# A change to a kernel

A Trainium2 kernel in Tile for eight cores. Each change is traced through the code before it is run; then its result is given, and at the end why.

## The inputs

From the reference program:

~~~python
D_MODEL = 1024
BATCH = 1
SEQ = 2048
DEPTH = 2
CHUNK = 64
Q_BLOCK = 128
CONV_K = 4
EPS = 1e-6
GLA_HEADS = 4
GLA_DK = 64
GLA_DV = 128
GLA_QK = GLA_HEADS * GLA_DK
GLA_WIDTH = GLA_HEADS * GLA_DV
GLA_GATE_RANK = 16
GLA_GATE_TEMP = 16.0
DIFF_HEADS = 4
DIFF_DH = 64
DIFF_DV = 2 * DIFF_DH
DIFF_QK = DIFF_HEADS * 2 * DIFF_DH
DIFF_WIDTH = DIFF_HEADS * DIFF_DV
MIX_WIDTH = GLA_WIDTH + DIFF_WIDTH
GLA_CONV_WIDTH = 2 * GLA_QK + GLA_WIDTH
SPLIT_SIZES = (GLA_QK, GLA_QK, GLA_WIDTH, GLA_GATE_RANK, GLA_WIDTH,
               DIFF_QK, DIFF_QK, DIFF_WIDTH, DIFF_WIDTH)
IN_WIDTH = 2 * GLA_QK + 2 * GLA_WIDTH + GLA_GATE_RANK + 2 * DIFF_QK + 2 * DIFF_WIDTH
kernel_name = "hybrid_gla_diffattn_adaln_trunk"
_drawn_inputs = setup_float32
def setup_float32(seed: int = 0) -> dict:
    key = jax.random.key(0)
    ks = jax.random.split(key, 18)
    f32 = jnp.float32
    L, D = DEPTH, D_MODEL
    n = lambda k, s, sc: (jax.random.normal(k, s, f32) * sc)
    return {
        "x": n(ks[0], (BATCH, SEQ, D), 1.0),
        "c": n(ks[1], (BATCH, D), 1.0),
        "w_ada": n(ks[2], (L, D, 3 * D), 0.5 * D ** -0.5),
        "b_ada": n(ks[3], (L, 3 * D), 0.02),
        "norm_g": 1.0 + n(ks[4], (L, D), 0.02),
        "w_in": n(ks[5], (L, D, IN_WIDTH), D ** -0.5),
        "conv_w": n(ks[6], (L, CONV_K, GLA_CONV_WIDTH), CONV_K ** -0.5),
        "w_gk": n(ks[7], (L, GLA_GATE_RANK, GLA_QK), GLA_GATE_RANK ** -0.5),
        "b_gk": n(ks[8], (L, GLA_QK), 0.1),
        "gla_norm_g": 1.0 + n(ks[9], (L, GLA_DV), 0.02),
        "qn_g": 1.0 + n(ks[10], (L, DIFF_DH), 0.02),
        "kn_g": 1.0 + n(ks[11], (L, DIFF_DH), 0.02),
        "lam_q1": n(ks[12], (L, DIFF_DH), 0.1),
        "lam_k1": n(ks[13], (L, DIFF_DH), 0.1),
        "lam_q2": n(ks[14], (L, DIFF_DH), 0.1),
        "lam_k2": n(ks[15], (L, DIFF_DH), 0.1),
        "diff_norm_g": 1.0 + n(ks[16], (L, DIFF_DV), 0.02),
        "w_out": n(ks[17], (L, MIX_WIDTH, D), MIX_WIDTH ** -0.5),
    }
def setup_float32(seed=0):
    import zlib
    import numpy as np
    out = dict(_drawn_inputs(seed))
    spreads = {}
    factors = {'b_ada': 2.755,
     'norm_g': 8.0,
     'w_gk': 3.956,
     'b_gk': 8.0,
     'gla_norm_g': 8.0,
     'qn_g': 8.0,
     'kn_g': 8.0,
     'lam_q1': 8.0,
     'lam_k1': 8.0,
     'lam_q2': 8.0,
     'lam_k2': 8.0,
     'diff_norm_g': 8.0}
    for name, (base, spread) in spreads.items():
        noise = np.random.default_rng([zlib.crc32(name.encode()), seed]).standard_normal(out[name].shape)
        drawn = base * np.exp(spread * noise) if base else spread * noise
        out[name] = __import__('jax').numpy.asarray(drawn.astype(out[name].dtype))
    for name, factor in factors.items():
        out[name] = (out[name] * factor).astype(out[name].dtype)
    return out
def setup_inputs():
    return {k: jnp.asarray(v).astype(jnp.bfloat16) for k, v in setup_float32(0).items()}
~~~

## The kernel

This version passes the check below. Parts that the changes do not touch are left out, as marked.

~~~python
import math
import numpy as np
import concourse.bass as bass
from concourse import mybir
from concourse.libnrt import PhysicalAddress, get_dma_mask_from_physical, logical_to_physical_core_id
F32, BF16, F16 = mybir.dt.float32, mybir.dt.bfloat16, mybir.dt.float16
AF = mybir.ActivationFunctionType
OP = mybir.AluOpType
AX = mybir.AxisListType
EPS = 1e-6
# ... lines 11 to 50 stand in the diff
def input_shard_spec():
    eight = ("core_a", "core_b", "hbm")
    return {
        "x": (None, eight, None),
        "w_ada": (None, None, eight),
        "b_ada": (None, eight),
    }
def _tables():
    ident = np.eye(128, dtype=np.float32)
    t = np.arange(128)
    same = (t[:, None] // 64) == (t[None, :] // 64)
    suf = (same & (t[:, None] > t[None, :])).astype(np.float32)
    chunk = np.zeros((128, 2), np.float32)
    chunk[:64, 0] = 1
    chunk[64:, 1] = 1
    common = np.concatenate([ident, suf, chunk], axis=1)
    per = np.zeros((8, 128, 256 + 8), np.float32)
    for r in range(8):
        s = r % 2
        for half in range(2):
            last = 64 * (2 * s + half + 1)
            per[r, half, last:256] = -1e30
            per[r, 64 + half, last:256] = -1e30
        per[r, :, 256 + 0:256 + r] = 1.0
    ind = np.zeros((128, 128), np.float32)
    for b in (0, 64):
        ind[b, :64] = 1
        ind[b + 1, 64:] = 1
    return common, per, ind
def kernel(tc, ins, outs):
    nc = tc.nc
    V, A, P, T = nc.vector, nc.scalar, nc.gpsimd, nc.tensor
    common_np, per_np, ind_np = _tables()
    common_d = nc.inline_tensor(common_np, name="common_tab")
    per_d = nc.inline_tensor(per_np, name="percore_tab")
    ind_d = nc.inline_tensor(ind_np, name="ind_tab")
    from contextlib import ExitStack
    with ExitStack() as es:
        pool = lambda n, b, **k: es.enter_context(tc.sbuf_pool(name=n, bufs=b, **k))
# ... lines 90 to 92 left out
        wk = pool("wk", 2)
        sm = pool("sm", 4)
        psM = es.enter_context(tc.psum_pool(name="psM", bufs=8))
        es.enter_context(tc.manual_schedule(engines={mybir.EngineType.PE, mybir.EngineType.SP, mybir.EngineType.DVE, mybir.EngineType.Activation, mybir.EngineType.Pool}))
# ... lines 97 to 182 left out
        def mod_g1(l):
            mf = mods[l][0]
            g1 = cst.tile([128, 8], F32, name=f"g1_{l}")
            V.scalar_tensor_tensor(g1[:], mf[:, 8:16], 1.0, ngT[:, l, :], op0=OP.add, op1=OP.mult)
            g16 = cst.tile([128, 8], F16, name=f"g16_{l}")
            V.tensor_copy(g16[:], mf[:, 16:24])
            mods[l][1], gate16[l] = g1, g16
        xf = lay.tile([128, 2, 1024], F32, name="xf")
        def norm_sq(src, a, halves=1):
# ... lines 192 to 194 left out
            for h in range(halves):
                A.activation(junk[:, h * w:(h + 1) * w], src[:, a, h * w:(h + 1) * w], AF.Square, accum_out=ss[:, h:h + 1])
# ... lines 197 to 201 left out
        def norm_xn(src, a, rs):
            xn = wk.tile([128, 1024], F16, name="xn", tag=f"P{a}")
            V.tensor_scalar(xn[:], src[:, a, :], rs[:], None, op0=OP.mult)
# ... lines 205 to 210 left out
        def hT_evac(eng, dst, src, k, mods_l):
            mf, g1 = mods_l
            if eng == "ACT":
                A.activation(dst, src, AF.Identity, scale=g1[:, k:k + 1], bias=mf[:, k:k + 1])
            else:
                V.tensor_scalar(dst, src, g1[:, k:k + 1], mf[:, k:k + 1], op0=OP.mult, op1=OP.add)
# ... lines 217 to 237 left out
        mod_g1(0)
# ... lines 239 to 250 left out
        def op(eng, dur, fn, deps=(), acq=(), rel=(), alt=0.0):
            o = dict(eng=eng, dur=dur, fn=fn, deps=[d for d in deps if d is not None], acq=acq, rel=rel, n=len(ops), alt=alt)
            ops.append(o)
            return o
# ... lines 255 to 277 left out
        def scaled(e, dst, src, g):
            if e == "ACT":
                return A.activation(dst, src, AF.Identity, scale=g)
            return V.tensor_scalar(dst, src, g, None, op0=OP.mult)
        def copy(e, dst, src):
            if e == "ACT":
                return A.copy(dst, src)
            return V.tensor_copy(dst, src)
# ... lines 286 to 290 left out
        prev = {}
        def layer(l):
# ... lines 293 to 297 left out
            qkn = lambda ci: lt_("kn" if ci == DK else "qn", [128, 2, 512])
# ... lines 299 to 301 left out
            use = lambda ci, k, o: prev.setdefault(("use", l, ci, k), []).append(o) or o
            H = b["hops"]
            war = prev.get("yt", [])
            def f_ones():
                P.memset(lt_("glrT", [17, 256])[:], 1.0)
            o_ones = op("Pool", 0.3, f_ones, [H[0]])
# ... lines 308 to 317 left out
            def qk(ci, a):
# ... lines 319 to 328 left out
                    V.tensor_reduce(x["ss"][:], x["sq"][:].rearrange("p (g d) -> p g d", d=64), axis=AX.X, op=OP.add)
                def f_rs():
                    x["rs"] = sm.tile([128, 8], F32, name="rs8")
                    rsqrt(x["rs"][:], x["ss"][:], 1.0 / 64, EPS)
                def f_n():
                    pv = x["ps"].rearrange("p (g d) -> p g d", d=64)
                    rb = x["rs"][:].unsqueeze(2).broadcast_to([128, 8, 64])
                    V.tensor_tensor(qkn(ci)[:, a, :].rearrange("p (g d) -> p g d", d=64), pv, rb, op=OP.mult)
                def f_t():
                    x["pt"] = psm(F16)
                    for h in range(4):
                        T.transpose(x["pt"][:, T128(h)], qkn(ci)[:, a, T128(h)], ident16[:])
                s = op("ACT", 0.48, f_sq, [p], acq=["t2k"])
                s = op("DVE", 0.6, f_red, [s], rel=["t2k"])
                s = op("Pool", 1.9, f_rs, [s])
                s = op("DVE", 0.6, f_n, [s], rel=[slot])
                s = op("PE", 0.25, f_t, [s], acq=["psM"])
                if isk:
                    e1 = op(ANY, 0.6, lambda e: scaled(e, mine()[:, :, 0, T128(a)], v4(x["pt"][:]), kgT[:, l:l + 1]), [s] + war, alt=0.48)
                    sends.append(op(ANY, 0.6, lambda e: scaled(e, mine()[:, :, 1, T128(a)], v4(x["pt"][:]), kgT[:, l:l + 1]), [e1], rel=["psM"], alt=0.48))
                else:
                    sends.append(op(ANY, 0.35, lambda e: copy(e, mine()[:, :, a, 256:384], v4(x["pt"][:])), [s] + war, rel=["psM"], alt=0.48))
            def vproj(a):
                x = {}
                get = lambda: alloc(x, "ps", lambda: psm()[:])
                p = proj2(DV, a, get, [], ["psM"])
                e1 = op(ANY, 0.6, lambda e: copy(e, mine()[:, :, 0, 384 + a * 128:512 + a * 128], v4(x["ps"])), [p] + war, alt=0.48)
                sends.append(op(ANY, 0.6, lambda e: copy(e, mine()[:, :, 1, 384 + a * 128:512 + a * 128], v4(x["ps"])), [e1], rel=["psM"], alt=0.48))
            for a in range(2):
                qk(DK, a)
                qk(DQ, a)
            for a in range(2):
                vproj(a)
            def xchg(key, shape, tag, src, stream, kw, dt=F16, sl=None):
                def f():
                    t = lt_(key, shape, dt, tag)
                    dst = t[:] if sl is None else t[:, sl]
                    with tc.collective(replica_groups=GROUPS, shared_outs=[dst], sems=1, stream=stream) as cc:
                        (recv,) = cc.sems
# ... lines 368 to 378 stand in the diff
            E = lambda: b["E"]
            us = []
            def uproj(c2):
                x = {}
                def f(cc_):
                    ps = alloc(x, "ps", psm)
                    ct = c2 * 2 + cc_
                    wt = win[GQK] if ct < 4 else win[GV]
                    for k in range(8):
                        T.matmul(ps[:, cc_ * 256:(cc_ + 1) * 256], lhsT=wt[:, k, T128(ct % 4)], rhs=hT()[:, :, k, :], start=(k == 0), stop=(k == 7))
                wci = GQK if c2 < 2 else GV
                p = use(wci, 1, op("PE", MM * 4, lambda: f(0), [H[0], H[1], W(wci, 0), W(wci)], acq=["psM"]))
                p = use(wci, 1, op("PE", MM * 4, lambda: f(1), [p]))
                us.append(op(ANY, 0.6, lambda e: copy(e, uT()[:, c2 * 2:c2 * 2 + 2, 3:259], x["ps"][:].rearrange("p (c t) -> p c t", c=2)),
                             [p] + prev.get("mixT", []), rel=["psM"], alt=0.48))
            for c2 in range(4):
                uproj(c2)
            def f_halo():
                t = lt_("halo_s", [128, 8, 3])
                V.memset(lt_("halo", [128, 9, 24])[:, 0, :], 0.0)
# ... lines 399 to 405 stand in the diff
            aux = lambda: lt_("aux", [128, 2560], F32, "mine")
            def ld_wout(k0, k1):
                return nc.sync.dma_start(out=alloc(b, "wo", lambda: wp.tile([128, 8, 1024], BF16, name="wout", tag="wout"))[:, k0:k1],
                                         in_=ins["w_out"][l].rearrange("(k p) c -> p k c", p=128)[:, k0:k1])
            def ld_wada(k0, k1):
                wada[1] = aux()[:, 1024:2560].bitcast(BF16).rearrange("p (k c) -> p k c", k=8)
                return nc.sync.dma_start(out=wada[1][:, k0:k1], in_=ins["w_ada"][1].rearrange("(k p) c -> p k c", p=128)[:, k0:k1])
            def landed(o):
                return op("NET", 0.3, None, [o])
            o_wo = [landed(op("DMA", 1.6, lambda k=k: ld_wout(k, k + 2), prev.get("outs", []) or [H[0]])) for k in range(0, 8, 2)]
            if l == 0:
                o_wada = landed(op("DMA", 2.4, lambda: ld_wada(0, 8), [a_e]))
            dgs = []
            def dgop(j, t):
                def f():
                    dg = lt_("dg", [128, 4, 8, 128], BF16, "dgr")
                    P.tensor_tensor(dg[:, j, t * 4:(t + 1) * 4], ident16[:].unsqueeze(1).broadcast_to([128, 4, 128]),
                                    cw[:, l * 32 + j * 8 + t * 4:l * 32 + j * 8 + t * 4 + 4].unsqueeze(2).broadcast_to([128, 4, 128]), op=OP.mult)
                return op("Pool", 1.0, f, prev.get("sin", []))
            dgs = [[dgop(j, t) for j in range(4)] for t in range(2)]
            def f_lam1():
                b["lt"] = sm.tile([128, 2, 64], F32, name="lt", bufs=1)
                b["ld"] = sm.tile([128, 2], F32, name="ld")
                for j in range(2):
                    V.tensor_tensor(b["lt"][:, j, :], gts[f"lam_q{j + 1}"][:, l, :], gts[f"lam_k{j + 1}"][:, l, :], op=OP.mult)
                V.tensor_reduce(b["ld"][:], b["lt"][:], axis=AX.X, op=OP.add)
            def f_lam2():
                b["le"] = sm.tile([128, 2], F32, name="le")
                A.activation(b["le"][:], b["ld"][:], AF.Exp)
            def f_lam3():
                b["nlam"] = cst.tile([128, 1], F32, name=f"nlam{l}")
                V.tensor_scalar(b["nlam"][:], b["le"][:, 1:2], b["le"][:, 0:1], lam_init, op0=OP.subtract, op1=OP.subtract)
            pgate = [H[0], b.get("parr")]
            o_lam = op("DVE", 0.5, f_lam1, pgate)
            o_lam = op("ACT", 0.1, f_lam2, [o_lam])
            o_lam = op("DVE", 0.13, f_lam3, [o_lam])
            if l == 0:
                def f_mask():
                    V.tensor_copy(maskb[:], percore[:, 0:256])
                    V.tensor_copy(ind[:], indf[:])
                o_mask = op("DVE", 0.35, f_mask, pgate)
                prev["mask"] = o_mask
# ... lines 448 to 482 left out
            o_ls = op("DVE", 0.6, f_ls, [p] + prev.get("sin", []), rel=["psM", "t2k"])
# ... lines 484 to 487 left out
            o_acum = op("Pool", 0.6, f_acum, [o_an])
            def silu2(y, out, p):
# ... lines 490 to 493 left out
                return op("DVE", 0.6, lambda: V.scalar_tensor_tensor(out(), y["e"][:], 1.0, y["ps"][:], op0=OP.add, op1=OP.mult), [e], rel=["t2k", "psM"])
            def conv(y, mms):
                y["ps"] = psm()
                for o, uf, df, w in mms:
                    for j in range(4):
                        u, d = uT()[:, uf[0], uf[1] + j:uf[1] + j + w], b["dg"][:, j, df, :]
                        T.matmul(y["ps"][:, o:o + w], lhsT=d if w == 256 else u, rhs=u if w == 256 else d, start=(j == 0), stop=(j == 3))
            yq, yk, yv = {}, {}, [{}, {}]
            p = op("PE", 0.9, lambda: conv(yq, [(ct * 256, (ct, 0), ct, 256) for ct in range(2)]), [o_h] + dgs[0], acq=["psM"])
            o_q = silu2(yq, lambda: lt_("qT", [128, 2, 256])[:].rearrange("p a c -> p (a c)"), p)
            p = op("PE", 0.9, lambda: conv(yk, [(a * 256 + ct * 128, (2 + ct, a * 128), 2 + ct, 128) for a in range(2) for ct in range(2)]),
                   [o_h] + dgs[0], acq=["psM"])
            o_ks = silu2(yk, lambda: lt_("ks", [128, 2, 256])[:].rearrange("p a c -> p (a c)"), p)
            o_kd = op("DVE", 0.35, lambda: V.tensor_tensor(lt_("kd", [128, 2, 256])[:], b["ks"][:], b["dec"][:], op=OP.mult), [o_ks, o_dec])
            o_v = []
            for a in range(2):
                p = op("PE", 0.9, lambda a=a: conv(yv[a], [(ct * 128, (4 + ct, a * 128), 4 + ct, 128) for ct in range(4)]), [o_h] + dgs[1], acq=["psM"])
                o_v.append(silu2(yv[a], lambda a=a: lt_("vv", [128, 2, 512])[:, a, :], p))
            o_st = None
            for n in range(4):
                def f_mm(n=n):
                    a, c = divmod(n, 2)
                    ps = x["st", n] = psm()
                    for pp in range(2):
                        for hh in range(2):
                            h = pp * 2 + hh
                            T.matmul(ps[hh * 64:(hh + 1) * 64, T128(pp)], lhsT=b["kd"][c * 64:(c + 1) * 64, a, h * 64:(h + 1) * 64],
                                     rhs=b["vv"][c * 64:(c + 1) * 64, a, T128(h)], start=True, stop=True)
                def f_st(n=n):
                    st = lt_("st", [128, 2, 4, 128], F32)
                    for pp in range(2):
                        u_ = x["st", n][:, T128(pp)]
                        if n == 0:
                            V.tensor_copy(st[:, pp, 0, :], u_)
                        else:
                            V.scalar_tensor_tensor(st[:, pp, n, :], st[:, pp, n - 1, :], b["an"][:, pp, n:n + 1], u_, op0=OP.mult, op1=OP.add)
                p = op("PE", 0.25, f_mm, [o_kd, o_v[n // 2]], acq=["psM"])
                o_st = op("DVE", 0.55, f_st, [p, o_an, o_st], rel=["psM"])
            def f_gs():
                gs = lt_("gs", [128, 258], F32, "ks")
                V.tensor_copy(gs[:, 0:256].rearrange("p (a f) -> p a f", a=2), b["st"][:, :, 3, :])
# ... lines 535 to 541 stand in the diff
                V.tensor_scalar(af[:], gr[:, :, 256:258], -1.0, None, op0=OP.add)
                V.tensor_tensor(af[:], af[:], msk.unsqueeze(2).broadcast_to([128, 8, 2]), op=OP.mult)
                V.tensor_scalar(af[:], af[:], 1.0, None, op0=OP.add)
                V.memset(wr[:, 6, :], 1.0)
                for r in range(5, -1, -1):
                    V.tensor_tensor(wr[:, r, :], wr[:, r + 1, :], af[:, r + 1, :], op=OP.mult)
                V.tensor_tensor(wr[:, 0:7], wr[:, 0:7], msk[:, 0:7].unsqueeze(2).broadcast_to([128, 7, 2]), op=OP.mult)
            o_wr = op("DVE", 1.6, f_wr, [a_s])
            sin = lambda pp: lt_(f"sin{pp}", [128, 128], F32, ("ls", "sin1")[pp])
            def f_sin0(r):
                u_ = b["gr"][:, r, 0:128]
                if r == 0:
                    b["sgate"] = P.tensor_scalar(sin(0)[:], u_, b["wr"][:, r, 0:1], None, op0=OP.mult)
                else:
                    tp = sm.tile([128, 128], F32, name="tp", bufs=1)
                    P.tensor_scalar(tp[:], u_, b["wr"][:, r, 0:1], None, op0=OP.mult)
                    P.tensor_tensor(sin(0)[:], sin(0)[:], tp[:], op=OP.add)
            def f_sin1(r0, r1):
                for r in range(r0, r1):
                    u_ = b["gr"][:, r, 128:256]
                    if r == 0:
                        V.tensor_scalar(sin(1)[:], u_, b["wr"][:, r, 1:2], None, op0=OP.mult)
                    else:
                        V.scalar_tensor_tensor(sin(1)[:], u_, b["wr"][:, r, 1:2], sin(1)[:], op0=OP.mult, op1=OP.add)
            p0 = p1 = o_wr
            for r in range(7):
                p0 = op("Pool", 0.57 if r == 0 else 1.15, lambda r=r: f_sin0(r), [p0])
                if r == 0:
                    p_g = p0
            for r0, r1 in ((0, 2), (2, 4), (4, 7)):
                p1 = op("DVE", 0.4 * (r1 - r0), lambda r0=r0, r1=r1: f_sin1(r0, r1), [p1])
            prev["sin"] = [p0, p1]
            def f_s16(pp):
                s16 = lt_("s16", [128, 2, 4, 128], F16, "vv")
                for n in range(4):
                    V.scalar_tensor_tensor(s16[:, pp, n, :], sin(pp)[:], b["acum"][:, pp, n:n + 1], b["st"][:, pp, n, :], op0=OP.mult, op1=OP.add)
            o_s16 = [op("DVE", 1.1, lambda pp=pp: f_s16(pp), [(p0, p1)[pp]]) for pp in range(2)]
            o_G = {}
            def gproj(bi, a):
                y = {}
                ci = (GZ, DZ)[bi]
                p = proj2(ci, a, lambda: alloc(y, "ps", psm)[:], [], ["psM"])
                def f_e():
                    y["e"] = wk.tile([128, 512], F32, name="sile", tag="t2k", bufs=3)
                    A.activation(y["e"][:], y["ps"][:], AF.Tanh, scale=0.5)
                def f_z():
                    V.scalar_tensor_tensor(lt_("G", [128, 2, 2, 512])[:, bi, a, :], y["e"][:], 1.0, y["ps"][:], op0=OP.add, op1=OP.mult)
                p = op("ACT", 0.48, f_e, [p], acq=["t2k"])
                o_G[bi, a] = op("DVE", 0.6, f_z, [p], rel=["t2k", "psM"])
            for bi in range(2):
                for a in range(2):
                    gproj(bi, a)
            def f_gb(hlf):
                ps = x["gb", hlf] = psm()
                for j in range(4):
                    tt = hlf * 4 + j
                    T.matmul(ps[:, T128(j)], lhsT=gate16[l][:, tt:tt + 1].broadcast_to([128, 128]), rhs=ident16[:], start=True, stop=True)
            o_gb = []
            for hlf in range(2):
                p = op("PE", 0.27, lambda hlf=hlf: f_gb(hlf), [a_e], acq=["psM"])
                o_gb.append(op(ANY, 0.6, lambda e, hlf=hlf: copy(e, aux()[:, hlf * 512:(hlf + 1) * 512], x["gb", hlf][:]), [p], rel=["psM"], alt=0.48))
            if l == 0:
                def f_add1():
                    mod_add(1, x["m1"])
                    return madd[1]
                def f_mod1():
                    x["m1"] = psm()
                    mod_mm(1, x["m1"])
                p = op("PE", 0.8, f_mod1, [o_wada], acq=["psM"])
                p = op("DVE", 0.1, f_add1, [p], rel=["psM"])
# ... lines 612 to 618 stand in the diff
            def mix_T(bi, a, deps):
                y = {}
                def f():
                    y["pt"] = psm(F16)
                    for h in range(4):
                        T.transpose(y["pt"][:, T128(h)], mix()[:, bi, a, T128(h)], ident16[:])
                p = op("PE", 0.25, f, deps, acq=["psM"])
                o_mT[bi, a] = op(ANY, 0.6, lambda e: scaled(e, mixT()[:, a, bi * 4:bi * 4 + 4, :], v4(y["pt"][:]), ogT[:, bi, l:l + 1]), [p], rel=["psM"], alt=0.48)
            def gla_out(a, hh):
                y = {}
                def f_o():
                    y["ps"] = psm()
                    for pp in range(2):
                        for c in range(2):
                            T.matmul(y["ps"][c * 64:(c + 1) * 64, T128(pp)],
                                     lhsT=b["qT"][hh * 64:(hh + 1) * 64, pp, a * 128 + c * 64:a * 128 + (c + 1) * 64],
                                     rhs=b["s16"][hh * 64:(hh + 1) * 64, pp, a * 2 + c, :], start=True, stop=True)
                def f_sq():
                    sq = wk.tile([128, 128], F16, name="sqo", bufs=1)
                    y["ss"] = sm.tile([128, 2], F32, name="ss4")
                    for pp in range(2):
                        A.activation(sq[:], y["ps"][:, T128(pp)], AF.Square, accum_out=y["ss"][:, pp:pp + 1])
                def f_rs():
                    y["rs"] = sm.tile([128, 2], F32, name="rs4")
                    rsqrt(y["rs"][:], y["ss"][:], 1.0 / 128, 4096.0 * EPS)
                def f_mix():
                    for pp in range(2):
                        h = pp * 2 + hh
                        V.scalar_tensor_tensor(mix()[:, 0, a, T128(h)], y["ps"][:, T128(pp)], y["rs"][:, pp:pp + 1], b["G"][:, 0, a, T128(h)], op0=OP.mult, op1=OP.mult)
                p = op("PE", 0.25, f_o, o_s16 + [o_q], acq=["psM"])
                p = op("ACT", 0.55, f_sq, [p])
                p = op("Pool", 0.85, f_rs, [p])
                return op("DVE", 0.53, f_mix, [p, o_G[0, a]], rel=["psM"])
            for a in range(2):
                mix_T(0, a, [gla_out(a, hh) for hh in range(2)])
            tl_ = {}
            last_s = last_ev = None
            osend = lambda: lt_("osend", [128, 8, 128], F16, "qn")
            o_os = []
            last_av = None
            for i in TILE_ORDER:
# ... lines 660 to 664 left out
                for q in range(0, nk, 512):
# ... lines 666 to 677 left out
                    last_s = op("PE", MM * w / 512 + (0.13 if q + w == nk else 0.0), f_s, [a_e, last_s, prev.get("mask")], acq=["psM", "psM"])
                    for m in range(2):
# ... lines 680 to 688 left out
                        last_ev = op("DVE", (0.07 if q == 0 else 0.13) + w / 960, f_ev, [last_s, last_ev], acq=["nS"] if q % 1024 == 0 else [], rel=["psM"])
                        evs[m].append(last_ev)
                for m in range(2):
# ... lines 692 to 701 left out
                    if npc == 2:
                        e = op("Pool", 0.15, lambda m=m, d=d: P.tensor_tensor(d["lt", m][:, 0:1], d["lt", m][:, 0:1], d["lt", m][:, 1:2], op=OP.add), [e])
# ... lines 704 to 712 left out
                    P.tensor_tensor(d["el"][:], d["l"][0], d["l"][0], op=OP.mult)
                    P.tensor_scalar(d["el"][:], d["el"][:], EPS, None, op0=OP.mult)
                o_D = op("DVE", 0.45, f_D, o_ex + [o_lam], acq=["D"])
                o_el = op("Pool", 0.35, f_el, [o_ex[0]])
                nb = nk // 128
                for b4 in range(0, nb, 4):
                    n4 = min(4, nb - b4)
                    y = {}
                    first, end = b4 == 0, b4 + 4 >= nb
                    def f_c(b4=b4, n4=n4, y=y, d=d):
                        y["pa"] = psm()
                        for j in range(n4):
                            bb = b4 + j
                            T.matmul(y["pa"][:, T128(j)], lhsT=d["P"][0][:, T128(bb)], rhs=ident16[:], start=True, stop=False)
                            T.matmul(y["pa"][:, T128(j)], lhsT=d["P"][1][:, T128(bb)], rhs=d["D"][:], start=False, stop=True)
                    def f_at(e, n4=n4, y=y):
                        y["at"] = wk.tile([128, 512], BF16, name="AT", bufs=3)
                        copy(e, y["at"][:, 0:n4 * 128], y["pa"][:, 0:n4 * 128])
                    def f_av(b4=b4, n4=n4, nb=nb, y=y, d=d, first=first):
                        if first:
                            d["po"] = psm()[:, 0:128]
                        for j in range(n4):
                            bb = b4 + j
                            T.matmul(d["po"], lhsT=y["at"][:, T128(j)], rhs=E()[:, bb // 2, 384 + (bb % 2) * 128:512 + (bb % 2) * 128],
                                     start=(bb == 0), stop=(bb == nb - 1), skip_group_check=True)
                    p = op("PE", MM * n4 / 2 + 0.05, f_c, [o_D], acq=["psM"], rel=["P0", "P1", "D"] if end else [])
                    p = op(ANY, 0.07 + 0.133 * n4, f_at, [p], acq=["AT"], rel=["psM"], alt=0.06 + 0.11 * n4)
                    last_av = op("PE", MM * n4 / 4 + 0.02, f_av, [p, last_av], acq=["psM"] if first else [], rel=["AT"])
                def f_ob(e, d=d):
                    d["ob"] = wk.tile([128, 128], F32, name="ob")
                    copy(e, d["ob"][:], d["po"])
                def f_oq(d=d):
                    sq = wk.tile([128, 128], F16, name="sqo", bufs=1)
                    d["so"] = sm.tile([128, 1], F32, name="so")
                    A.activation(sq[:], d["ob"][:], AF.Square, accum_out=d["so"][:])
                def f_or(d=d):
                    d["ro"] = sm.tile([128, 1], F32, name="ro")
                    rsqrt(d["ro"][:], d["so"][:], 1.0 / 128, d["el"][:])
                p = op(ANY, 0.2, f_ob, [last_av], acq=["ob"], rel=["psM"], alt=0.2)
# ... lines 752 to 759 stand in the diff
            for a in range(2):
                mix_T(1, a, [op("DVE", 0.35, lambda a=a: f_mixd(a), [a_o, o_G[1, a]])])
            def f_out(a, hlf, k0):
                ps = alloc(x, ("y", a, hlf), psm)
                for k in range(k0, k0 + 4):
                    T.matmul(ps[:], lhsT=mixT()[:, a, k, :], rhs=b["wo"][:, k, hlf * 512:(hlf + 1) * 512],
                             start=(k == 0), stop=(k == 7), skip_group_check=True)
            def f_yt(a, hlf):
                x["yt", a, hlf] = wk.tile([128, 512], F32, name="yt", tag="t2k", bufs=3)
                V.tensor_tensor(x["yt", a, hlf][:], x["y", a, hlf][:], aux()[:, hlf * 512:(hlf + 1) * 512], op=OP.mult)
            def f_res(a, hlf):
                hs = slice(hlf * 512, (hlf + 1) * 512)
                dst = xf if l == 0 else lt_("xo", [128, 2, 1024], BF16, "E")
                V.tensor_tensor(dst[:, a, hs], (xb if l == 0 else xf)[:, a, hs], x["yt", a, hlf][:], op=OP.add)
            def f_sqx(a, hlf):
                if hlf == 0:
                    x["nss", a] = sm.tile([128, 2], F32, name="ss")
                junk = wk.tile([128, 1024], F32, name="junk", tag="nS", bufs=NSB)
                A.activation(junk[:, 0:512], xf[:, a, hlf * 512:(hlf + 1) * 512], AF.Square, accum_out=x["nss", a][:, hlf:hlf + 1])
            outs_, yts, rss, fin, xfs = [], [], [], [], []
            for a in range(2):
                res, cps = [], []
                for hlf in range(2):
                    p = op("PE", MM * 4, lambda a=a, hlf=hlf: f_out(a, hlf, 0), [o_mT[0, a]] + o_wo[0:2], acq=["psM"])
                    p = op("PE", MM * 4, lambda a=a, hlf=hlf: f_out(a, hlf, 4), [p, o_mT[1, a]] + o_wo[2:4])
                    outs_.append(p)
                    q = op("DVE", 0.65, lambda a=a, hlf=hlf: f_yt(a, hlf), [p, o_gb[hlf]], acq=["t2k"], rel=["psM"])
                    yts.append(q)
                    r = op("DVE", 0.65, lambda a=a, hlf=hlf: f_res(a, hlf), [q], rel=["t2k"])
                    if l == 0:
                        cps.append(r)
                        res.append(op("ACT", 0.62, lambda a=a, hlf=hlf: f_sqx(a, hlf), [r, res[-1] if res else None], acq=["nS"], rel=["nS"]))
                    else:
                        fin.append(r)
                if l == 0:
                    def f_nrs(a=a):
                        ss, rs = x["nss", a], sm.tile([128, 1], F32, name="rs")
                        P.tensor_tensor(ss[:, 0:1], ss[:, 0:1], ss[:, 1:2], op=OP.add)
                        rsqrt(rs[:], ss[:, 0:1], 1.0 / 1024, EPS)
                        x["nrs", a] = rs
                    rss.append(op("Pool", 1.0, f_nrs, res))
                    xfs.append(cps)
            if l == 1:
                last = None
                for c in range(4):
                    last = op("DMA", 2.55, None, [op("NET", 2.9, None, [fin[c]]), last])
                op("Pool", 0.3, lambda: final_gather(b["xo"]), fin)
            if l == 0:
                prev["yt"] = yts
                prev["outs"] = outs_
                B[1]["hops"] = h_ops(1, [(lambda a=a: norm_xn(xf, a, x["nrs", a]), [rss[a]] + xfs[a]) for a in range(2)], prev["g1"], [])
                prev["mixT"] = [p]
        def h_ops(l, xs, g1op, extra):
            res = []
            y = {}
            for a in range(2):
# ... lines 816 to 826 left out
                else:
                    p = op("DVE", 0.67, f_xn, xs[a][1], acq=[f"P{a}"])
                    p = op("PE", 0.7, f_xt, [p], acq=["psM", "psM"], rel=[f"P{a}"])
                hs = [op("DVE" if k < 4 else "ACT", 0.27 if k < 4 else 0.35, lambda f=f_he, k=k: f("DVE" if k < 4 else "ACT", k=k), [p, g1op] + extra) for k in range(8)]
                res.append(op("NET", 0.0, None, hs, rel=["psM", "psM"]))
# ... lines 832 to 834 left out
        def final_gather(xo):
            CHK = [(a, slice(hlf * 512, (hlf + 1) * 512)) for a in range(2) for hlf in range(2)]
            yr = [wp.tile([128, 8, 512], BF16, name=f"yr{c}", tag=f"win{c}") for c in range(4)]
            with tc.collective(replica_groups=GROUPS, shared_outs=[y[:] for y in yr], sems=4, stream="y") as cc:
                for arm in tc.SwitchCoreId([mybir.EngineType.Pool, mybir.EngineType.SP]):
# ... lines 840 to 858 left out
        t0 = op("NET", 0.0, None, acq=["psM"] * 4)
        B[0]["win"], B[0]["hops"] = win, h_ops(0, xps, t0, [])
        B[1]["win"] = {}
        def win_loads(l, ci, deps):
            n = 0.45 if ci == GLR else 1.59
            for k in range(2):
# ... lines 865 to 867 left out
                d = list(deps) + prev.get(("use", l - 1, ci, 0), []) + prev.get(("use", l - 1, ci, 1), [])
                o = op("DMA", n, lambda ci=ci, k0=k0, k=k: load_win(l, B[l]["win"], ci, k0, 4 * k + 4), d)
                o["free"] = l == 0 and ci in (DK, DQ, DV, GQK, GLR, GV)
                B[l]["arr", ci, k] = op("NET", 0.3, None, [o])
        B[0]["arr", DK, 0] = op("NET", 0.0, None)
        o = op("DMA", 1.59, lambda: gated(load_win(0, win, DK, 4, 8), madd[0]))
        o["free"] = True
        B[0]["arr", DK, 1] = op("NET", 0.3, None, [o])
# ... lines 876 to 879 left out
        B[0]["parr"] = op("NET", 0.5, None, [o])
# ... lines 881 to 887 left out
~~~

## The check

Each version is built for the chip and then run in the instruction-level simulator with its race detector on. The run must end, and the outputs must be finite and agree with the reference within bounds. A version can fail by a data race, a semaphore race, a deadlock, NaN or inf, wrong values, a read of memory that it has not written, or a refusal by the build. The simulator fills memory that was never written with NaN and refuses most reads of bytes that still belong to an earlier tile. Tile gives a tile its slot at its first write; tiles of one tag take their slots in the order in which the code first writes them, while other ready work may be reordered; a deadlock over slots is found when the kernel is built. The race detector takes semaphore waits and drains, with what follows from them, as order. Queue order serves between TensorE's matmuls and transposes, except in the row-tile case below; on another engine it does not order a compute instruction's write after an earlier compute instruction's read, whatever the distance. It also counts as data races, when nothing orders them, two engines on one PSUM bank and 32-partition quadrant, reads included; two matmuls from different row tiles of one tiling mode into one bank and quadrant; and two Pool instructions in which different Q7 cores both read or both write the same 16 partitions, the cores being counted from each operand's start partition. A wait on an engine's compute instruction covers its earlier compute instructions. Most reads of SBUF or PSUM bytes last written under another tensor's name are refused, padding included.

## Change 1, to the kernel above

~~~diff
--- before.py
+++ after.py
@@ -11,40 +11,40 @@
 NSB = 6
 MM = 0.263
 ORDER = [(int(t.rstrip("av")), "ACT" if t[-1] == "a" else "DVE") for t in """
-0 19 20 132 1v 5a 2v 8a 3v 7a 129 10v 6a 11v 4v 24 15a 21 13v 16a 131 9 12v 51 17a 14a 50 22 18 52 128 25 126 68 53a 32
-23 54v 130 69 55 28 60 33 70a 71v 61 34 29 72 26 56v 77 35 62a 63v 57 78 36 58a 127 27 73v 59a 89 64 79a 483 37 80v 90
-74 81 30 91a 65v 85 484 75a 92v 66 76a 86 67v 38 125 31 82v 100 87a 40 88a 39 83 101 84v 93 103 94 102a 48 41 104 136v
-133v 106 95 105a 49 134a 135v 107 97 108a 98 42 96 137 99a 109v 202 110 138a 43 204 203v 233 111 205a 139 236 234v 140a
-239 186 235v 46 47 237v 242 238v 198 112 499 123 500 113 240v 199 241v 243v 267 200a 194 244v 481 245a 124 268v 206 269v
-195 44 201v 482 207v 141v 247a 246 270 250 273 114v 271v 190 505 45 272v 154 274v 196a 507 248 506 275v 157 155a 197v
-150 158a 156v 115 508 147 249v 151a 159v 187 479 152v 148a 116 149v 260 188a 276 119 261a 144 189v 480 142 145a 257 277v
-143a 146 278v 251 279a 153v 117 254 120 258v 164 252v 160 162 166 161v 491 253 118 281a 191 280 163v 284 165v 301 167v
-304 492 168v 255a 302v 282 169 192a 208 283v 256 170 259 489 490 303v 209 262 285 305v 263a 264a 291 286a 306v 210 265
-171 501 502 211 294 292a 307 193v 295a 287 212v 288 266v 308v 329 289a 332 309v 310a 335 330v 503 290 172 293 331v 296
-357 173v 312a 493 311 504 315 333v 174 485 297a 334v 494 175 298a 360 336v 377 337v 313 338a 176 121 358v 486 380 314v
-359v 177 322 340a 497 181v 122 316 339 178 323v 317v 487 319 498 343 182v 318 341 320a 299 342v 321 495 179 183v 488 324
-344 496 325a 326a 350 180 345a 361v 351a 362v 347 363a 327 346 378v 397 588 379v 348a 364a 381v 411 366 382v 349 582 352
-328v 398v 384a 365v 587 383a 184v 367 584 370 353a 368v 354a 371a 386 385v 369 583 400a 399v 372 387 412v 401a 355 413v
-390 388v 391a 403 414a 356v 585 389 402v 392 373a 185v 374a 404 415a 417 375 405a 300v 217 416v 393a 213 586 394a 376v
-223 214a 418 227 224a 419v 395 406 407v 420 218a 215 396v 408a 228a 421v 409 216v 422a 423 410v 219 424v 425 220v 229
-426 221 225 230v 222a 427 589 435 226v 428 440 429v 432v 430 433 431a 231 434v 232a 436 441 437v 438v 446 442v 439a 447
-443v 444a 451 448v 445 449v 452 450a 457v 576 453v 458 454v 465a 459v 578 464a 462v 577 455a 461v 460v 466a 456 463a 580
-579 467 510 590v 509 468v 591a 574 511 592v 581 469 512a 519 575 513v 474a 475a 471v 477a 514 472v 520 476a 473v 470v
-478 642 521a 522v 527 515v 523 536 516 528 517a 524v 518a 537 529a 530v 525 538a 544 526v 531 539v 559 545 540 532v 593
-546a 547a 533 594v 548 534a 541v 535a 549 542 550a 595 543v 565 596a 551v 566 552 553 562 567v 554 563 654 564a 597v 655
-598 656a 600 555 560 599a 657v 601a 602 682 561a 658 683v 685 659a 556 684v 686v 688 691 687v 557 689v 716 690v 558a 643
-692v 719 568v 644a 646 693v 569 694a 717v 570 722 718v 647 571 720v 572 725 721v 648a 650 695 699 696a 573v 645v 606
-649v 723v 613 724v 607a 750 697 726v 651 614a 698v 728a 608v 709 615v 703 710v 700 704v 652a 706 729 733 701a 609v 610
-653v 727v 702 611a 705 751v 622 707a 753 612v 620 730a 708 752v 711 618 754v 616 603 712v 617v 713a 756 731 619v 604a
-660 714 732v 661a 605v 734 715v 737 621v 735a 623v 743 738a 740 624v 744a 755v 778 625 736 739 757v 626 741a 781 758v
-742 759a 784 627 779v 745 780v 806 782v 761a 760 764 783v 809 785v 786v 628 826 746v 787a 762 807v 829 763v 808v 771
-747a 810v 788 789a 765 792 748 629v 768 766a 790 637v 812a 630 767 631 638v 769a 791v 772a 632 770 749v 796 639v 773
-797a 633 793 774v 811v 799 775a 794a 634 800v 846 827v 813a 860 828v 635 795 798 830v 801 814v 802a 636 803a 831v 832a
-816 847v 819 776 817v 833a 820v 835 818 849a 804 777v 821 834v 848v 822a 815 836 823a 852 861v 824 839 850a 862v 837v
-863a 840v 838 864a 805v 866 841 851v 842a 825v 843a 853 865v 844 640v 867 854a 868a 855 845v 641v 869 856a 857a 870a 858
-871a 662 666 872 663a 672 859v 676 667a 664 873v 673a 874 677a 665v 668 875 674 669v 876 678 670 675v 671a 877 679v 888
-881v 878v 882 879 883a 884 880v 885 680 886v 889 681a 887v 896 890v 900 891v 892 902 893 897 894v 901 895v 898v 904 899v
-903 906 908 905 907
+0 19 20 129 1v 17a 10v 7a 12v 14a 132 2v 5a 3v 11v 22 8a 21 4v 6a 128 13v 15a 9 16a 51 127 40 18 23 52 126 68 131 53a 24
+41 54v 69 50 136v 130 133v 60 34 70a 25 55 38 134a 35 71v 61 135v 26 77 72 39 62a 56v 63v 78 28 27 64 57 73v 79a 85 58a
+80v 32 29 89 59a 81 65v 90 115 33 66 91a 86 125 67v 82v 36 92a 116 74 87a 137 75v 88a 30 76v 83 37 138a 84a 103 93 44
+106 31 94 100 95 45 97 139 101 140a 104 102v 42 96 107 105v 232 46 108v 235 43 98 233v 234v 238 499 99a 204 47 236v 202
+205a 198 237v 203a 109v 141v 500 241 110 266 239v 111 142 143a 240v 144 48 49 145a 242v 194 146 243v 244a 269 112 491
+117 492 199 267v 113 268v 272 270v 195 497 118 246a 271v 245 249 275 273v 190 505 114v 498 274v 147 276v 196a 247 277v
+200a 300 507 248v 191 506 148a 197v 278a 149v 259 487 301v 508 250 260v 303 253 251a 302v 279 481 256 283 488 254a 304v
+306 280a 150 305v 483 307v 482 328 308v 157 151a 281 329v 123 311a 484 252 282v 255 154 257v 152v 284 155a 153v 312 287
+121 330v 158a 124 258 285a 156v 261 206 288a 159v 262a 489 263a 122 201v 331 192a 164 264 166 207v 332v 309a 162 334 119
+333v 490 160 161v 290 163v 286 310 314 291a 289 120 165v 293 167v 292 294a 356 168v 295 359 265v 296a 485 486 169 335v
+297a 208 186 313v 495 496 170 337a 298 209 193v 321 336v 171 357v 187 479 480 322a 358v 338 342 339a 360v 376 379 318
+299v 361v 315 319a 377v 340 210 503 172 211 316a 378v 396 362a 410 380v 317 341v 320 501 323 504 173v 188a 346 365 324a
+325a 349 347a 326 493 382a 502 350v 343 381v 174 327v 363a 344v 175 397v 494 345 383a 348 176 398v 351 364v 352a 353a
+384v 177 369 181v 389 370a 366 354 182v 390a 386 400a 178 183v 367a 399a 385 368 355v 411v 371 179 412v 387a 372v 413a
+401v 388 180 391 185v 373a 403 414a 392a 374 404v 393a 415v 416 405 375v 394 417 184v 406a 407a 587 418a 395v 419 189v
+212 420a 216 402 421a 226 408 213a 222 217a 422 409v 227a 214 223a 423v 428v 424 215v 218 425 228 219v 426 224 220 229v
+221a 427 588 225v 435 429v 583 432v 230 433 231a 430 589 434v 440 431a 584 436 582 441 437v 586 438v 446 442v 439a 585
+447 443v 444a 451 448v 445 449v 452 450a 457v 576 453v 458 454v 464a 462v 574 465a 459v 577 455a 461v 460v 466a 456 463a
+580 575 467 510 590v 509 468v 591a 578 511 592v 581 469 512a 519 579 513v 474a 475a 471v 477a 514 472v 520 476a 473v
+470v 478 544 521a 522v 536 515v 523 537 516 538a 527 517v 539v 518a 528 524v 540 548 529a 530v 549 541v 531 525 550a 545
+526v 551a 542 546a 593 532v 543a 547v 533 594a 565 534v 535a 595 642 596a 552 553 654 554 643 655 650 644a 597v 656a
+645v 559 657v 555 600 598 601a 682 599a 602 685 683v 560 684v 688 686v 561a 566 687v 691 689v 567a 716 651 690v 692v 719
+652a 556 693v 694a 717v 722 557 718v 720v 725 721v 696a 562 695 699 723v 563 724v 726v 558a 750 727v 697 646 728a 564v
+698v 753 568v 756 653v 569 647 751v 570 730a 729 752v 733 709 571 754v 700 572 710v 703 701a 706 755v 731 704a 778 732v
+702 648a 573v 705 757v 707a 734 649v 613 759a 735v 737 758v 781 779v 708 614a 606 760 764 738v 761a 615v 743 740 780v
+610 782v 607a 762 603 783v 611a 608v 711 604a 736 609v 739 744a 612v 784 712a 622 741a 605v 620 616 713a 618 763v 714
+742 617v 745 658 746a 619v 747a 771 659a 748 621v 768 772a 623v 765 769a 624v 660 749v 766a 625 715v 806 785v 809 661a
+626 786v 767 787a 770 807v 773 826 808v 627 829 774v 810v 846 775a 788 789a 792 811v 776 827v 860 828v 812a 628 790 777v
+830v 831v 813a 791v 815 629v 796 799 797a 793 800a 814v 832a 630 637v 816 631 794a 819 638v 833a 795 632 639v 798 801
+817a 820a 633 834v 818 802a 847v 821 803a 839 634 822a 848v 836 823a 840a 861v 849a 837v 635 863a 862v 838 641v 841 850a
+824 864a 636 851v 825v 853 865v 842a 843a 804 867 640v 854a 868a 835 855 844 869 805v 662 870v 676 663a 852 672 845v 666
+866 871a 856v 664 667a 857a 872 677a 665v 673a 858 873v 668 859v 874 669v 678 875 670 674 679v 671a 876 888 675v 877 884
+881v 878v 882 879 883a 680 880v 681a 885 889 886v 887v 892 890v 900 896 891v 902 893 897 894v 901 895v 898v 904 899v 906
+908 903 905 907
 """.split()]
 TILE_ORDER = [7, 6, 5, 4, 3, 2, 1, 0]
 GROUPS = [list(range(8))]
@@ -368,11 +368,11 @@
                         cc.remote_dma_broadcast_einops(dst, src(), remote_sem=recv, **kw)
                         cc.wait_inc(recv, 16, expected_ns=2500, acquire=[dst])
                 return f
-            def xfer(dur, o, src):
+            def xfer(dur, o, src, post=0.6):
                 n = op("NET", 0.9, None, [o])
                 d = op("DMA", dur, None, [n])
                 d["xsrc"] = src
-                return op("NET", 0.6, None, [d])
+                return op("NET", post, None, [d])
             AG, A2A = dict(repeat="R p f -> S p R f"), dict(rearrange="R p S f -> S p R f")
             o_e = op("Pool", 0.3, xchg("E", [128, 8, 640], "E", lambda: b["mine"][:], "qkv", A2A), sends)
             a_e = xfer(3.65, o_e, sends)
@@ -399,7 +399,7 @@
                 return V.tensor_copy(t[:], uT()[:, :, 256:259])
             o_h = o_hs = op("DVE", 0.15, f_halo, us)
             o_h = op("Pool", 0.3, xchg("halo", [128, 9, 24], "halo", lambda: b["halo_s"][:].rearrange("p c t -> p (c t)"), "halo", AG, sl=slice(1, 9)), [o_h, o_e])
-            o_h = xfer(0.14, o_h, [o_hs])
+            o_h = xfer(0.14, o_h, [o_hs], 1.5)
             def f_hin():
                 b["gate"] = V.tensor_copy(uT()[:, :, 0:3], b["halo"][:, bass.ds(pid_v, 1), :].rearrange("p o (c t) -> p (o c) t", t=3))
             o_h = op("DVE", 0.1, f_hin, [o_h])
@@ -535,7 +535,7 @@
                 return V.tensor_copy(gs[:, 256:258], b["acum"][:, :, 3])
             p = op("DVE", 0.3, f_gs, [o_st, o_acum])
             o_s = op("Pool", 0.3, xchg("gr", [128, 8, 258], "dgr", lambda: b["gs"][:], "state", AG, F32), [p, o_h, o_q])
-            a_s = xfer(2.95, o_s, [p])
+            a_s = xfer(2.95, o_s, [p], 1.2)
             def f_wr():
                 gr = b["gr"]
                 af, wr = lt_("af", [128, 8, 2], F32), lt_("wr", [128, 8, 2], F32)
@@ -612,7 +612,7 @@
                 m = p
                 p = op("Pool", 0.3, lambda: mod_ag(1), [p, o_s])
                 p = xfer(0.04, p, [m])
-                prev["g1"] = op("DVE", 0.1, lambda: mod_g1(1), [p])
+                o_ag1 = p
             mix = lambda: lt_("mix", [128, 2, 2, 512])
             mixT = lambda: lt_("mixT", [128, 2, 8, 128], F16, "uT")
             o_mT = {}
@@ -752,8 +752,10 @@
                 p = op("ACT", 0.3, f_oq, [p])
                 p = op("Pool", 0.8, f_or, [p, o_el])
                 o_os.append(op("DVE", 0.2, lambda i=i, d=d: V.tensor_scalar(osend()[:, i, :], d["ob"][:], d["ro"][:], None, op0=OP.mult), [p, a_e], rel=["ob"]))
-            o_o = op("Pool", 0.3, xchg("orecv", [128, 8, 128], "kn", lambda: b["osend"][:], "o", A2A), o_os + [o_s] + ([prev["g1"]] if l == 0 else []))
+            o_o = op("Pool", 0.3, xchg("orecv", [128, 8, 128], "kn", lambda: b["osend"][:], "o", A2A), o_os + [o_s] + ([o_ag1] if l == 0 else []))
             a_o = xfer(0.75, o_o, o_os)
+            if l == 0:
+                prev["g1"] = op("DVE", 0.1, lambda: mod_g1(1), [o_ag1, o_os[-1], o_os[-2]])
             def f_mixd(a):
                 ov = b["orecv"][:].rearrange("p (h s) f -> p h s f", s=2)
                 V.tensor_tensor(v4(mix()[:, 1, a, :]), ov[:, :, a, :], v4(b["G"][:, 1, a, :]), op=OP.mult)
~~~

### Trace

1. Hunks in order.
 - ORDER: a new emission order of operation numbers, with a/v engine marks. It touches no shape, but it decides the first-write order of every pool tag and PSUM tile.
 - `xfer` gains `post=0.6`, used as the duration of its last NET operation.
 - Halo passes 1.5 and state passes 1.2. These are durations only.
 - In layer 0, the `mod_g1(1)` operation leaves its place after the mod gather, and the name `o_ag1` keeps the gather's last NET.
 - `o_o` depends on `o_ag1` instead of `prev["g1"]`. `mod_g1(1)` is created after `a_o`, with deps `o_ag1` and the last two osend writes.

2. Does `post` change any instruction? `op("NET", post, None, [d])` has `fn=None`, and both calls without the argument and calls with it return the same kind of operation. `cc.wait_inc(recv, 16, expected_ns=2500, acquire=[dst])` is untouched. The value can reach the chip only through the order derived from it, and that order is printed.

3. Do the operation numbers fit ORDER? `n=len(ops)`, so moving one `op` call renumbers what lies between the two places.
 - The fixed stretch for gproj is four groups of PE, PE, ACT, DVE: 186, 187, 188a, 189v up to 198, 199, 200a, 201v. Both orders carry those marks.
 - f_gb takes 202 to 205, f_mod1 is 206, f_add1 is 207v, the mod gather is 208, and its xfer is 209, 210, 211.
 - Before, 212v was g1 and gla_out began at PE 213, ACT 214a. After, gla_out begins at PE 212, ACT 213a, Pool 214, DVE 215v. The new text has `212`, `213a`, `214`, `215v`.
 - The first mix_T was 221, 222a and is now 220, 221a; the text has `220 229v 221a`. A mark belonging to the wrong engine would show here, and none does.

4. Where does numbering meet again? Backwards from f_out: 435, 436 PE, 437v, 438v, 439a fits the marks in both lists, and the two mixd groups are 429v, 430, 431a and 432v, 433, 434v. So before, o_o was 425 with xfer 426 to 428. After, o_o is 424, xfer is 425, 426, 427, and g1 is 428v. The new list reads `423v 428v 424 215v 218 425 228 219v 426 ... 427 588 225v 435 429v`. Thus 428 carries the DVE mark, and layer 1 numbering is unchanged.

5. Are g1's dependencies emitted first? The list gives `208` then `209`, `210`, `211` in the middle of the attention, and 423v, the last osend write, directly before 428v. `f_add1` (207v) and `f_mod1` (206) stand earlier, in the order 206, 207v, 208. So `mods[1][0]` has its collective before `mod_g1` reads it. `mod_g1(1)` writes fresh constant tiles, `g1_1` and `g16_1`, with `V.scalar_tensor_tensor` on SBUF operands and `V.tensor_copy` to F16, the same legal operands as before.

6. Who reads `g1_1` and `gate16[1]` first? `h_ops(1, ..., prev["g1"], [])` runs at the end of layer 0's tracing, after `prev["g1"]` is set, so no KeyError arises. Its evacuations list `g1op` in their deps and have numbers after 452, which the list places after 428v. Layer 1's f_gb reads `gate16[1]`; its operations lie beyond 509, emitted later still. The tiles are written before their readers, and the DVE-to-ACT and DVE-to-PE orders come from tile tracking.

7. What did the removed edge g1 -> o_o protect? Could the "o" gather now overtake the mod gather? Both are Pool operations: 208 is far ahead of 424 in the one list, so every core issues them in the same order. The list also emits 428v before 424, so even the tracing order g1, then o_o, persists. On the chip, o_o is not held by 428v; it needs `osend`, whose last writer is 423v.
 The two receive into different buffers, `mf` and `orecv` (tag "kn"), and each collective asks for its own semaphore through `sems=1`. The body of `mod_ag` is left out, so its semaphore use cannot be followed further. No printed line makes them share one.

8. Is `orecv` on tag "kn" clear of `kn`? The last readers of `kn` are layer 0's transposes. They feed `sends`, then o_e, then a_e, and every osend write has `a_e` in its deps. Number 424 is past all of them. `shared_outs=[dst]` is where the collective takes the slot for peers. `osend` on "qn" is likewise behind the query transposes through a_e.

9. Could the new order start a reused slot too early?
 - `gs` on "ks": ks is last read by f_kd, and f_gs depends on o_st, which follows o_kd.
 - `gr` on "dgr": [p, o_h, o_q], where p follows the value convolutions and o_kd the key ones; o_q covers the query convolution.
 - `s16` on "vv" comes after the state matmuls through `p0, p1`.
 - `mixT` on "uT": written after gla_out, which needs o_s16 and hence all convolutions.
 - `aux` on "mine": f_gb and the w_ada load depend on a_e.
 These are dependencies that the order must respect, and the samples taken obey them.

10. Layer 1 pieces pulled forward: the dgops are 582 to 589, dependent on `prev["sin"]`. In the new list 587, 588, 583, 589, 584, 582, 586, 585 fall among 407 to 447, after the Pool sin chain of layer 0. The wout loads are 574, 576, 578, 580. The first listed is 576, after `452 450a 457v`, so all four `outs_` groups (435/436, 440/441, 446/447, 451/452) are emitted. NET 577, 575, 581, 579 each stand after their DMA. `alloc(b, "wo", ...)` makes the tile at whichever load is first.

11. Do slot counts deadlock? PSUM has eight slots, and the `acq`/`rel` fields account for psM, t2k, nS, AT, ob, P0/P1 and D. For the final part, f_out groups appear as 435, 440, 436, 441, 437v, 438v, 446, 442v, 439a, 447: at most three or four output banks open, with transposes released earlier. The tail `436 431a`-style interleaving puts PE 441 after mixT evacuation 431a. Of the tags outside that accounting, rs8/ss8 have four tiles a layer in four slots, and `tp` is used by Pool alone, in order. A full count over 909 entries is not formed, and the consumer of ORDER is left out.

12. Weighing. The numbering shift agrees with every mark sampled, the moved operation comes before its readers, and the duration changes emit nothing. The riskiest access is the "o" exchange no longer being tied to g1; `428v 424` in the list and the separate buffers and `sems=1` close it as far as shown. What remains is an unseen slot conflict in the reshuffled order, which would be a deadlock. The forecast is that the version passes.

Verdict before the run: it passes the check (chance of passing: 80 in 100).

### Result

The version passed the check.

## Why change 1 passed

A near version deadlocked:

~~~text
concourse.bass_interp.DeadlockException: Deadlock detected!
Tile AT_836 (needed by I-837, InstTensorCopy from kernel.py::285) is waiting for a slot of tag 'AT' (without tag= or offset=, a tile's tag is its name) of pool 'wk' (bufs=3); all of that tag's slots are held by AT_808, AT_823, AT_834.
If the tiles on a line above must be live at the same time, raise bufs= for their tag or give some of them another tag.
Core 0, ins I-839, InstMatmult from kernel.py::736 deadlocked waiting for instruction I-837, InstTensorCopy from kernel.py::285 to complete in instruction I-839
[cut]
~~~

From that version to this one:

~~~diff
--- before.py
+++ after.py
@@ -12,38 +12,38 @@
 MM = 0.263
 ORDER = [(int(t.rstrip("av")), "ACT" if t[-1] == "a" else "DVE") for t in """
-0 19 20 132 1v 5a 2v 8a 3v 7a 129 10v 6a 11v 4v 24 15a 21 13v 16a 131 9 12v 51 17a 14a 50 22 18 52 128 25 126 68 53a 32
-23 54v 130 69 55 28 60 33 70a 71v 61 34 29 72 26 56v 77 35 62a 63v 57 78 36 58a 127 27 73v 59a 89 64 79a 483 37 80v 90
-74 81 30 91a 65v 85 484 75a 92v 66 76a 86 67v 38 125 31 82v 100 87a 40 88a 39 83 101 84v 93 103 94 102a 48 41 104 136v
-133v 106 95 105a 49 134a 135v 107 97 108a 98 42 96 137 99a 109v 202 110 138a 43 204 203v 232a 233 111 205a 139 235v 234v
-236 140a 238v 237v 239 186 46 47 241v 240v 242 198 112 499 123 500 113 199 243v 266v 267 200a 194 244v 481 245a 124 268v
-206 269v 195 44 201v 482 207v 141v 246 247a 270 248 250 272v 271v 273 114v 190 505 45 154 274v 196a 507 506 275v 157
-155a 197v 150 158a 156v 115 508 147 249v 151a 159v 187 479 152v 148a 116 149v 259 260 188a 276 119 256 257 253 254 251
-252v 255a 258v 261a 144 189v 480 142 145a 277v 143a 146 278v 279a 153v 117 120 164 160 162 166 161v 491 118 280 281a 191
-163v 282 284 165v 300v 301 167v 303v 302v 304 492 168v 169 192a 208 283v 170 489 490 209 262 285 305v 263a 264a 290 291
-286a 306v 210 265 171 501 502 211 293 294 287 288 289a 292a 307 193v 295a 172 173v 174 175 176 177 178 179 180 184v 181v
-182v 183v 185v 212v 308v 328v 329 331v 330v 332 309v 310a 334v 333v 335 503 296 356v 336v 357 311 312a 493 504 313 315
-485 297a 494 298a 359v 358v 360 376v 361v 377 337v 338a 121 486 379v 378v 380 314v 321 322 339 340a 497 122 316 318 319
-317v 320a 323v 487 498 341 343 299 342v 495 488 324 344 496 325a 326a 349 350 345a 346 347 348a 351a 362v 363a 327 396v
-381v 397 588 364a 410v 398v 411 366 382v 582 352 383a 384a 365v 587 367 584 369 370 353a 368v 354a 371a 386 385v 583
-400a 399v 372 387 412v 401a 355 413v 389 390 388v 391a 403 414a 585 402v 392 373a 374a 404 415a 417 375 405a 216v 217
-416v 393a 213 586 394a 222a 223 214a 418 226v 227 224a 419v 395 406 407v 420 218a 215 408a 228a 421v 409 422a 423 219
-424v 425 220v 229 426 221 225 230v 427 589 435 428 440 429v 432v 430 433 431a 231 434v 436 441 437v 438v 446 442v 439a
-447 443v 444a 451 448v 445 449v 452 450a 457v 576 453v 458 454v 465a 459v 578 464a 462v 577 455a 461v 460v 466a 456 463a
-580 579 467 510 590v 509 468v 591a 574 511 592v 581 469 512a 519 575 513v 474a 475a 471v 477a 514 472v 520 476a 473v
-470v 478 642 521a 522v 527 515v 523 536 516 528 517a 524v 518a 537 529a 530v 525 538a 544 526v 531 539v 559 545 540 532v
-593 546a 547a 533 594v 548 534a 541v 535a 549 542 550a 595 543v 565 596a 551v 566 552 553 562 567v 554 563 654 564a 597v
-655 598 656a 600 555 560 599a 657v 601a 602 682 561a 658 683v 685 659a 556 684v 686v 688 691 687v 557 689v 716 690v 558a
-643 692v 719 568v 644a 646 693v 569 694a 717v 570 722 718v 647 571 720v 572 725 721v 648a 650 695 699 696a 573v 645v 606
-649v 723v 613 724v 607a 750 697 726v 651 614a 698v 728a 608v 709 615v 703 710v 700 704v 652a 706 729 733 701a 609v 610
-653v 727v 702 611a 705 751v 622 707a 753 612v 620 730a 708 752v 711 618 754v 616 603 712v 617v 713a 756 731 619v 604a
-660 714 732v 661a 605v 734 715v 737 621v 735a 623v 743 738a 740 624v 744a 755v 778 625 736 739 757v 626 741a 781 758v
-742 759a 784 627 779v 745 780v 806 782v 761a 760 764 783v 809 785v 786v 628 826 746v 787a 762 807v 829 763v 808v 771
-747a 810v 788 789a 765 792 748 629v 768 766a 790 637v 812a 630 767 631 638v 769a 791v 772a 632 770 749v 796 639v 773
-797a 633 793 774v 811v 799 775a 794a 634 800v 846 827v 813a 860 828v 635 795 798 830v 801 814v 802a 636 803a 831v 832a
-816 847v 819 776 817v 833a 820v 835 818 849a 804 777v 821 834v 848v 822a 815 836 823a 852 861v 824 839 850a 862v 837v
-863a 840v 838 864a 805v 866 841 851v 842a 825v 843a 853 865v 844 640v 867 854a 868a 855 845v 641v 869 856a 857a 870a 858
-871a 662 666 872 663a 672 859v 676 667a 664 873v 673a 874 677a 665v 668 875 674 669v 876 678 670 675v 671a 877 679v 888
-881v 878v 882 879 883a 884 880v 885 680 886v 889 681a 887v 896 890v 900 891v 892 902 893 897 894v 901 895v 898v 904 899v
-903 906 908 905 907
+0 19 20 129 1v 17a 10v 7a 12v 14a 132 2v 5a 3v 11v 22 8a 21 4v 6a 128 13v 15a 9 16a 51 127 40 18 23 52 126 68 131 53a 24
+41 54v 69 50 136v 130 133v 60 34 70a 25 55 38 134a 35 71v 61 135v 26 77 72 39 62a 56v 63v 78 28 27 64 57 73v 79a 85 58a
+80v 32 29 89 59a 81 65v 90 115 33 66 91a 86 125 67v 82v 36 92a 116 74 87a 137 75v 88a 30 76v 83 37 138a 84a 103 93 44
+106 31 94 100 95 45 97 139 101 140a 104 102v 42 96 107 105v 232 46 108v 235 43 98 233v 234v 238 499 99a 204 47 236v 202
+205a 198 237v 203a 109v 141v 500 241 110 266 239v 111 142 143a 240v 144 48 49 145a 242v 194 146 243v 244a 269 112 491
+117 492 199 267v 113 268v 272 270v 195 497 118 246a 271v 245 249 275 273v 190 505 114v 498 274v 147 276v 196a 247 277v
+200a 300 507 248v 191 506 148a 197v 278a 149v 259 487 301v 508 250 260v 303 253 251a 302v 279 481 256 283 488 254a 304v
+306 280a 150 305v 483 307v 482 328 308v 157 151a 281 329v 123 311a 484 252 282v 255 154 257v 152v 284 155a 153v 312 287
+121 330v 158a 124 258 285a 156v 261 206 288a 159v 262a 489 263a 122 201v 331 192a 164 264 166 207v 332v 309a 162 334 119
+333v 490 160 161v 290 163v 286 310 314 291a 289 120 165v 293 167v 292 294a 356 168v 295 359 265v 296a 485 486 169 335v
+297a 208 186 313v 495 496 170 337a 298 209 193v 321 336v 171 357v 187 479 480 322a 358v 338 342 339a 360v 376 379 318
+299v 361v 315 319a 377v 340 210 503 172 211 316a 378v 396 362a 410 380v 317 341v 320 501 323 504 173v 188a 346 365 324a
+325a 349 347a 326 493 382a 502 350v 343 381v 174 327v 363a 344v 175 397v 494 345 383a 348 176 398v 351 364v 352a 353a
+384v 177 369 181v 389 370a 366 354 182v 390a 386 400a 178 183v 367a 399a 385 368 355v 411v 371 179 412v 387a 372v 413a
+401v 388 180 391 185v 373a 403 414a 392a 374 404v 393a 415v 416 405 375v 394 417 184v 406a 407a 587 418a 395v 419 189v
+212 420a 216 402 421a 226 408 213a 222 217a 422 409v 227a 214 223a 423v 428v 424 215v 218 425 228 219v 426 224 220 229v
+221a 427 588 225v 435 429v 583 432v 230 433 231a 430 589 434v 440 431a 584 436 582 441 437v 586 438v 446 442v 439a 585
+447 443v 444a 451 448v 445 449v 452 450a 457v 576 453v 458 454v 464a 462v 574 465a 459v 577 455a 461v 460v 466a 456 463a
+580 575 467 510 590v 509 468v 591a 578 511 592v 581 469 512a 519 579 513v 474a 475a 471v 477a 514 472v 520 476a 473v
+470v 478 544 521a 522v 536 515v 523 537 516 538a 527 517v 539v 518a 528 524v 540 548 529a 530v 549 541v 531 525 550a 545
+526v 551a 542 546a 593 532v 543a 547v 533 594a 565 534v 535a 595 642 596a 552 553 654 554 643 655 650 644a 597v 656a
+645v 559 657v 555 600 598 601a 682 599a 602 685 683v 560 684v 688 686v 561a 566 687v 691 689v 567a 716 651 690v 692v 719
+652a 556 693v 694a 717v 722 557 718v 720v 725 721v 696a 562 695 699 723v 563 724v 726v 558a 750 727v 697 646 728a 564v
+698v 753 568v 756 653v 569 647 751v 570 730a 729 752v 733 709 571 754v 700 572 710v 703 701a 706 755v 731 704a 778 732v
+702 648a 573v 705 757v 707a 734 649v 613 759a 735v 737 758v 781 779v 708 614a 606 760 764 738v 761a 615v 743 740 780v
+610 782v 607a 762 603 783v 611a 608v 711 604a 736 609v 739 744a 612v 784 712a 622 741a 605v 620 616 713a 618 763v 714
+742 617v 745 658 746a 619v 747a 771 659a 748 621v 768 772a 623v 765 769a 624v 660 749v 766a 625 715v 806 785v 809 661a
+626 786v 767 787a 770 807v 773 826 808v 627 829 774v 810v 846 775a 788 789a 792 811v 776 827v 860 828v 812a 628 790 777v
+830v 831v 813a 791v 815 629v 796 799 797a 793 800a 814v 832a 630 637v 816 631 794a 819 638v 833a 795 632 639v 798 801
+817a 820a 633 834v 818 802a 847v 821 803a 839 634 822a 848v 836 823a 840a 861v 849a 837v 635 863a 862v 838 641v 841 850a
+824 864a 636 851v 825v 853 865v 842a 843a 804 867 640v 854a 868a 835 855 844 869 805v 662 870v 676 663a 852 672 845v 666
+866 871a 856v 664 667a 857a 872 677a 665v 673a 858 873v 668 859v 874 669v 678 875 670 674 679v 671a 876 888 675v 877 884
+881v 878v 882 879 883a 680 880v 681a 885 889 886v 887v 892 890v 900 896 891v 902 893 897 894v 901 895v 898v 904 899v 906
+908 903 905 907
 """.split()]
 TILE_ORDER = [7, 6, 5, 4, 3, 2, 1, 0]
~~~

The tag that the message names is `AT`: `y["at"] = wk.tile([128, 512], BF16, name="AT", bufs=3)` is first written by `f_at` and freed only by that group's `f_av`, and the `f_av` are chained through `last_av`. Counting ops puts tile 7 of layer 0 at 232 to 265, with `f_at` 251, 254, 257, 260 and `f_av` 252, 255, 258, 261.

This version's list writes `260v`, then `251a`, then `254a`, filling three slots. It then issues 252 and 255 before `257v`, so freed slots exist for the fourth tile.

The near list reads `259 260 188a 276 119 256 257 253 254 251 252v 255a 258v 261a`. There 260, 257 and 254 take all three slots before 251. Their readers 261, 258 and 255 all come after 252, which needs 251's tile.

That matches the message: three `AT` tiles held, an `InstTensorCopy` (251 has no `a` mark, so DVE) waiting for a fourth, and an `f_av` `InstMatmult` waiting for that copy. The message gives no op numbers, but its counts fit the list: AT_823 to AT_834 leaves room for the copy of 257 and for the PSUM tile and eight matmuls of 253, AT_836 follows AT_834 and its copy at once, as 251 follows 254, and I-839, from line 736 in `f_av`, comes after I-837 and the PSUM tile of 252.

The rule, from the check's account of Tile and from the message: tiles of a tag take slots in written order, so a fourth first write must follow a release. Only `ORDER` differs between the two versions, so both lists number the code with `mod_g1` moved; the near list's marks, such as `212v` and `232a`, are left from the numbering before the move.

On a chip. No chip run of this version is shown, and a pass in the simulator leaves that open.

The trace in hindsight. The forecast was right. Steps 3 to 5 did the useful work: the renumbering is real, 428 is the moved `mod_g1`, and the recounted ids fit the new list.

Step 11 asked the deciding question but never ran tag `AT`. It rested on "the `acq`/`rel` fields account for", while the printed list fixes the order. Its "at most three or four output banks open" overstates: with 435, 440 open, 437v closing before 446, and 442v before 451, the count is two. Its `436 431a` is not in the list, which reads `431a 584 436`, as it must, since 436 depends on 431.

Step 7's semaphore doubt rests on the left-out `mod_ag`, and step 8's account of `shared_outs` is a guess. The pass settles the open slot conflict of step 12.

To carry over. When an operation moves in a kernel driven by a numbered order list, renumber the operations and walk each small tag through the new list: with `bufs=3` and chained readers, a first write listed while all three slots are held needs one of them to be freed by a reader that waits neither for that write nor for work behind it on its engine.
